# A change to a kernel

A Trainium2 kernel in raw Bass. Each change is traced through the code before it is run; then its result is given, and at the end why.

## The inputs

From the reference program:

~~~python
D_MODEL = 1024
BATCH = 1
SEQ = 512
DEPTH = 1
DEC_BATCH = 8
DEC_SEQ = 4
PAST_LEN = 2048
PAGE_SIZE = 128
HEAD_DIM = 64
HEADS_PER_GROUP = 8
DIL_GROUPS = ((128, 1), (512, 4), (2048, 16))
N_DIL = len(DIL_GROUPS)
N_ATTN_HEADS = N_DIL * HEADS_PER_GROUP
ATTN_WIDTH = N_ATTN_HEADS * HEAD_DIM
ATTN_OUT = HEADS_PER_GROUP * HEAD_DIM
ROT_DIM = HEAD_DIM // 4
ROPE_THETA = 500000.0
QUERY_BLOCK = 128
CONV_WIDTH = D_MODEL
CONV_K = 3
N_EXPERT_GROUPS = 4
EXPERTS_PER_GROUP = 4
TOP_K_IN_GROUP = 2
D_EXPERT = 512
RMS_EPS = 1e-6
IN_COLS = 3 * CONV_WIDTH + 3 * ATTN_WIDTH + 2 * D_MODEL
kernel_name = 'hybrid_conv_dilattn_hmoe_step'
~~~

The reference program's inputs, by name, type and shape:

~~~text
x_prompt: float32 [1, 512, 1024]
x_sample: float32 [8, 4, 1024]
cache_k1: float32 [1, 8, 128, 8, 64]
cache_v1: float32 [1, 8, 128, 8, 64]
cache_k2: float32 [1, 8, 512, 8, 64]
cache_v2: float32 [1, 8, 512, 8, 64]
cache_k3: float32 [1, 8, 2048, 8, 64]
cache_v3: float32 [1, 8, 2048, 8, 64]
state_conv: float32 [1, 8, 2, 1024]
c_prompt: float32 [1, 1024]
c_sample: float32 [8, 1024]
norm1_g: float32 [1, 1024]
norm2_g: float32 [1, 1024]
normf_g: float32 [1024]
w_ada: float32 [1, 1024, 6144]
b_ada: float32 [1, 6144]
w_in: float32 [1, 1024, 9728]
conv_w: float32 [1, 3, 1024]
w_conv_out: float32 [1, 1024, 1024]
w_attn_out: float32 [1, 512, 1024]
w_o: float32 [1, 1024, 1024]
w_rg: float32 [1, 1024, 4]
b_rg: float32 [1, 4]
w_re: float32 [1, 1024, 16]
b_re: float32 [1, 16]
w1: float32 [1, 4, 4, 1024, 512]
w3: float32 [1, 4, 4, 1024, 512]
w2: float32 [1, 4, 4, 512, 1024]
~~~

## The kernel

This version passes the check below. Parts that the changes do not touch are left out, as marked.

~~~python
from contextlib import ExitStack
import concourse.bass as bass
from concourse import mybir
F32 = mybir.dt.float32
F32R = mybir.dt.float32r
BF16 = mybir.dt.bfloat16
U16 = mybir.dt.uint16
I32 = mybir.dt.int32
ALU = mybir.AluOpType
ACT = mybir.ActivationFunctionType
AX = mybir.AxisListType
P = 128
D = 1024
KC = D // P
SEQ = 512
DEC_B, DEC_T = 8, 4
NS = DEC_B * DEC_T
NT = SEQ + NS
HALF = NT // 2
TILES = SEQ // P
HD = 64
HEADS = 8
GROUPS = 3
AC = HEADS * HD // P
WINDOWS = (128, 512, 2048)
SCALE = HD ** -0.5
EPS = 1e-6
NEG = -3.0e38
NE, DE = 16, 512
FC = DE // P
TS = 96
MAX_TILES = NE + (2 * NT) // TS
MAX_PAIRS = (MAX_TILES + 1) // 2
XTILES = 2 * MAX_PAIRS + 1
TABLE = 32
COUNT_STEPS = -(-NT // TS) - 1
COL_Q = 3 * D
COL_GC = COL_Q + 3 * GROUPS * AC * P
COL_GA = COL_GC + D
B_P = 9 * AC
A_P = 3 * KC
C_P = 4 * KC
D_P = KC
A0, C0 = B_P, B_P + A_P
D0 = C0 + C_P
N_P = D0 + D_P
RING = 4
LEAD = 3
BLOCK = 512
ADA_FIRST = (0, 2, 1, 3)
ADA_MID = (4, 5, 6, 7, 8, 9, 10, 11)
ADA_AT = {4 * i + 3: nb for i, nb in enumerate(ADA_MID)}
SLOTS_B = 2 * 9
UNIT_SLOTS = 4
DEC_G0 = 2 * 46
UNITS = TILES
KEYS_P = SEQ + 2 * P
KEYS_S = 2 * SEQ + P + GROUPS * NS
ROT = 8
XA_AT = {3: (0,), 4: (1,), 5: (2, 3), 6: (4, 5), 7: (6,)}
XA_BANK = (7, 5, 6, 0, 1, 7, 5, 6)
def _build(nc, x_prompt, x_sample, cache_k1, cache_v1, cache_k2, cache_v2, cache_k3, cache_v3,
# ... lines 63 to 70 left out
    x_rows = nc.dram_tensor("x_rows", [XTILES * TS, D], F32, kind="Internal").ap()
# ... lines 72 to 74 left out
    class Region:
        def __init__(self, at):
            self.at = at
        def __call__(self, name, shape, dt=F32):
            n = 2 if dt in (BF16, U16) else 4
            for s in shape[1:]:
                n *= s
            t = nc.alloc_sbuf_tensor_at(name, shape, dt, offset=self.at)
            self.at += -(-n // 32) * 32
            assert self.at <= top, (name, self.at, top)
            return t
    keep = Region(base)
    ident = keep("ident", [P, P])
    small = keep("small", [P, 96])
    fold = keep("fold", [P, 32])
    cT = keep("cT", [P, KC, 32])
    stT = keep("stT", [P, KC, 2 * DEC_B])
    modT = keep("modT", [P, 6 * KC, 9])
    mrow = keep("mrow", [P, BLOCK])
    A1 = keep("A1", [P, KC, 9])
    A2 = keep("A2", [P, KC, 9])
    last2 = keep("last2", [P, KC, 2 + 2 * DEC_B])
    stat = keep("stat", [P, 8])
    rstd = keep("rstd", [P, 8])
    oT_at = keep.at
    oT = keep("oT", [P, AC, NT])
    yb_at = keep.at
    adar = Region(yb_at)("adar", [P, RING, 2, BLOCK])
    yb = keep("yb", [P, KC, NT])
    hHi = keep("hHi", [P, KC, NT], F32R)
    hraw = Region(keep.at)("hraw", [P, KC, NT])
    hLo = keep("hLo", [P, KC, NT], F32R)
    wraw_at = keep.at
    wraw = keep("wraw", [P, RING, KC, P])
    whi = keep("whi", [P, RING, KC, P], F32R)
    wlo = keep("wlo", [P, RING, KC, P], F32R)
    c_region = keep.at
    QB = keep("QB", [P, GROUPS, AC, DEC_B, NS])
    kTn = keep("kTn", [P, GROUPS, AC, NS])
    Vn = keep("Vn", [GROUPS * NS, AC, P])
    r = Region(oT_at)
    junk = r("junk", [P, D])
    ctok = r("ctok", [9, D])
    assert r.at <= yb_at
    r = Region(c_region)
    adarD = r("adarD", [P, RING, 2, BLOCK])
    xt = r("xt", [P, TILES + 1, D])
# ... lines 122 to 126 left out
    first_rings = (adar, adarB, adarC, adarD)
    r = Region(keep.at)
    ropec = r("ropec", [P, NT])
    ropes = r("ropes", [P, NT])
# ... lines 131 to 204 left out
    cst = r("cst", [P, 96])
    sqp = r("sqp", [P, TILES + 1, KC])
    sqj = r("sqj", [P, TILES + 1, P], BF16)
    slotf = r("slotf", [P, 2, 5])
# ... lines 209 to 211 left out
    brb = r("brb", [P, 2, 20])
    r = Region(h2_at)
    h2 = r("h2", [P, TILES + 1, D])
    lg_at = r.at
    lg = r("lg", [P, 5, 20])
# ... lines 217 to 221 left out
    ends = r("ends", [P, 7, NE])
    upto = Region(r.at)("upto", [P, NE, NE])
    cmpt = r("cmpt", [1, TABLE, NE])
    eidf = r("eidf", [1, TABLE + 16])
    tab = r("tab", [1, TABLE + 4], I32)
    assert r.at <= toks_at
    r = Region(oT_at)
    e13 = r("e13", [P, 2, 2, KC, DE])
    e1, e3 = e13[:, :, 0], e13[:, :, 1]
    e2_at = r.at
    xa = Region(wraw_at - (TILES + 1) * D * 4)("xa", [P, TILES + 1, D])
    lgr = Region(wraw_at)("lgr", [P, NT])
    e2 = r("e2", [P, 2, FC, D])
    h2T_at = r.at
    xg = r("xg", [TS, 2, D])
    xgT = r("xgT", [P, 2, KC, TS])
    sil = r("sil", [P, 2, FC, TS])
    hid_at = r.at
    hid = r("hid", [P, 2, FC, TS])
    hidLo = Region(hid_at)("hidLo", [P, 2, FC, TS], F32R)
    yev = r("yev", [TS, 2, D])
    assert r.at <= x2_at
    e2Lo = Region(e2_at)("e2Lo", [P, 2, FC, D], F32R)
    r = Region(h2_at)
    e2Hi = r("e2Hi", [P, FC, D], F32R)
    hidHi = r("hidHi", [P, FC, TS], F32R)
    assert r.at <= lg_at
    r = Region(h2T_at)
    xaT = r("xaT", [P, KC, NT])
    assert r.at <= x2_at
    r = Region(oT_at)
    ya = r("ya", [P, TILES + 1, D])
    yb2 = r("yb2", [P, TILES + 1, D])
    junk3 = r("junk3", [P, D])
    psum = nc.alloc_psum_tensor("psum", [P, 8, 512], F32)
    BANK_S, BANK_O, BANK_KV, BANK_MISC = 2, 5, 6, 7
# ... lines 258 to 266 left out
    wo = w_o[0].rearrange("(k p) n -> p k n", p=P)
    w1_v = w1[0].rearrange("g e (k p) f -> (g e) p k f", p=P)
    w3_v = w3[0].rearrange("g e (k p) f -> (g e) p k f", p=P)
    w2_v = w2[0].rearrange("g e (k p) f -> (g e) p k f", p=P)
    xp_v = x_prompt[0].rearrange("(n b a) d -> a b n d", b=4, a=TILES)
    yp_v = y_prompt[0].rearrange("(n b a) d -> a b n d", b=4, a=TILES)
# ... lines 273 to 275 left out
    def ada_source(nb, j):
        return wada[:, 2 * j:2 * j + 2, BLOCK * nb:BLOCK * nb + BLOCK]
    def piece_source(m):
        if m < A0:
            c, j = divmod(m, 9)
            g, kv = divmod(j, 3)
            col = COL_Q + GROUPS * AC * P * kv + AC * P * g + P * c
            return win[:, :, col:col + P]
        if m < C0:
            f, j = divmod(m - A0, 3)
            return win[:, :, D * j + P * f:D * j + P * f + P]
        assert m >= D0
        return wo[:, :, P * (m - D0):P * (m - D0) + P]
    def branch_source(j, cols):
        if j == 0:
            return wco[:, :, cols], wraw[:, 0]
        if j == 2:
            return wao[:, :, cols], wraw[:, 2, 0:AC]
        return (wgc if j == 1 else wga)[:, :, cols], wraw[:, j]
    kn_rows = nc.dram_tensor("kn_rows", [GROUPS, NS, AC * P], F32, kind="Internal").ap()
    vn_rows = nc.dram_tensor("vn_rows", [GROUPS, NS, AC * P], F32, kind="Internal").ap()
    SHIFTS = []
# ... lines 298 to 311 left out
    SHIFTS_AB = len(SHIFTS)
    ZERO_AT = list(range(RING, RING + 36, 4))
    ZERO_N = len(ZERO_AT)
    parts = ((1, 0), (1, 1), (2, 0), (2, 1), (0, 0))
    kv_units = [(half, kv, g, rp) for kv in range(2) for half in range(2) for g, rp in parts]
    K_UNITS = 2 * len(parts)
    k_steps = [(w, cp) for w in range(K_UNITS) for cp in range(1 if kv_units[w][2] == 0 else 2)]
    TILE0 = {(1, 0): 0, (1, 1): 2, (2, 0): 4, (2, 1): 6, (0, 0): 8}
    NEW_COL = 9 * P
    def cache_source(w):
        half, kv, g, rp = kv_units[w]
        v = caches[g][kv][0, 4 * half:4 * half + 4]
        if g == 0:
            return v.rearrange("b n h d -> n b (h d)")
        return v.rearrange("b (n r) h d -> n b r (h d)", r=4 if g == 1 else 16)[:, :, 2 * rp:2 * rp + 2, :]
    def kv_tiles(w):
        return 1 if kv_units[w][2] == 0 else 2
# ... lines 329 to 333 left out
    EXP_AT = {slot_of["K", n_k // 2] + 1: 0, slot_of["V", K_UNITS] + 1: 1}
    NORM_AT = {i + 1: half for i, half in EXP_AT.items()}
    def unit_end(w):
        return slot_of["V", w] if w >= K_UNITS else slot_of["K", max(x for x in range(n_k) if k_steps[x][0] == w)]
    def scored_at(i):
        if i == 0 or dec_slots[i - 1][0] != "K":
            return None
        w, cp = k_steps[dec_slots[i - 1][1]]
        return w if cp == 1 or kv_units[w][2] == 0 else None
    def unit_index(w):
        m = DEC_G0 // 2 + 5 if w < 2 else (DEC_G0 + unit_end(w - 2)) // 2 + 7
        return min(m, C0 + RING - 1)
    def kind(m):
        if m < A0:
            return "qkv"[m % 3]
        return ("u", "c", "b")[(m - A0) % 3]
    def unit_at(G, slot):
        c, r_ = divmod(G - SLOTS_B, SLOTS_B)
        a, s = divmod(r_, UNIT_SLOTS)
        if s != slot or not 0 <= c < AC or a >= TILES:
            return None
        return c * UNITS + a, c, a
    with ExitStack() as ctx:
        def sem(name):
            return ctx.enter_context(nc.semaphore(name))
# ... lines 359 to 383 left out
        hi_done = sem("hi_done")
# ... lines 385 to 438 left out
        late_in = sem("late_in")
# ... lines 440 to 448 left out
        ss2_done = sem("ss2_done")
        h2_done = sem("h2_done")
        xa_done = sem("xa_done")
        xaT_pe = sem("xaT_pe")
# ... lines 453 to 458 left out
        lg_pe = sem("lg_pe")
        rt_dve = sem("rt_dve")
        rt_act = sem("rt_act")
        oh_done = sem("oh_done")
        pos_pe = sem("pos_pe")
        slot_done = sem("slot_done")
        tab_done = sem("tab_done")
        zrow_done = sem("zrow_done")
        xz_out = sem("xz_out")
        disp_out = sem("disp_out")
        xg_in = [sem("xg_in0"), sem("xg_in1")]
        e1_in = [sem("e1_in0"), sem("e1_in1")]
        e3_in = [sem("e3_in0"), sem("e3_in1")]
        e2_in = [sem("e2_in0"), sem("e2_in1")]
        xgT_pe = sem("xgT_pe")
        xgT_ev = sem("xgT_ev")
        a_pe = sem("a_pe")
        ab_pe = sem("ab_pe")
        sil_done = sem("sil_done")
        hid_done = sem("hid_done")
        ye_pe = sem("ye_pe")
# ... lines 480 to 494 left out
        def misc_before(G, part):
            n = 0
            for g in range(G + 1):
                for q in range(3):
                    if (g, q) >= (G, part):
                        return n
                    n += misc_use(g, q)
            return n
        def misc_use(G, part):
            m = G // 2
            if part == 0:
                return G % 2 == 0 and 2 <= m < B_P + 2 and kind(m - 2) in "kv"
            if part == 1:
                return G % 2 == 1 and m in ADA_AT
            return G % 2 == 0 and m - 1 in ADA_AT
        MISC = {(G, q): misc_before(G, q) for G in range(2 * C0) for q in range(3) if misc_use(G, q)}
        MISC_ALL = len(MISC)
        @block.sync
        def _(sp):
# ... lines 514 to 585 left out
            def shift_v3(b, j):
                n = (WINDOWS[2] - DEC_T) // 4
                src = cache_v3[0, b, DEC_T + j * n:DEC_T + (j + 1) * n].rearrange("b r h d -> (b r h d)")
                dst = v3_s[0, b, j * n:(j + 1) * n].rearrange("b r h d -> (b r h d)")
                sp.dma_start(dst.rearrange("(x y) -> x y", x=64), src.rearrange("(x y) -> x y", x=64))\
                    .then_inc(shift_out, 16)
# ... lines 592 to 597 left out
            for m in range(D0, N_P):
# ... lines 599 to 605 left out
                if m == N_P - 2:
                    sp.wait_ge(grp, 2 * D0)
                    sp.wait_ge(g_lo, 2 * KC)
                    sp.dma_start(x2[0:NS, TILES, :], xs_v).then_inc(xr_in, 16)
                    sp.wait_ge(wr_pad, 1)
                    sp.dma_start(wr[:, :, 0:4], w_rg[0].rearrange("(k p) n -> p k n", p=P)).then_inc(late_in, 16)
                    sp.dma_start(wr[:, :, 4:20], w_re[0].rearrange("(k p) n -> p k n", p=P)).then_inc(late_in, 16)
            sp.dma_start(tri[:, :], k_tri).then_inc(late_in, 16)
            sp.dma_start(cst[:, :], k_small).then_inc(late_in, 16)
            sp.dma_start(br[:, 0:4], b_rg.to_broadcast([P, 4])).then_inc(late_in, 16)
            sp.dma_start(br[:, 4:20], b_re.to_broadcast([P, 16])).then_inc(late_in, 16)
            sp.dma_start(e1[:, 0], w1_v[0]).then_inc(e1_in[0], 16)
            sp.dma_start(e3[:, 0], w3_v[0]).then_inc(e3_in[0], 16)
            for j in range(RING):
                shift_v3(slice(KC - 1, KC), j)
            sp.wait_ge(grp, 2 * N_P)
            sp.dma_start(e2[:, 0], w2_v[0]).then_inc(e2_in[0], 16)
            sp.dma_start(e2[:, 1], w2_v[1]).then_inc(e2_in[1], 16)
            sp.wait_ge(h2_done, TILES + 1)
            sp.dma_start(e1[:, 1], w1_v[1]).then_inc(e1_in[1], 16)
            sp.dma_start(e3[:, 1], w3_v[1]).then_inc(e3_in[1], 16)
            sp.dma_start(tokt[:, 0, :], normf_g.rearrange("(a n) -> a n", a=1).to_broadcast([P, D])).then_inc(late_in, 16)
            sp.wait_ge(disp_out, 160)
            sp.dma_start(xg[:, 0, :], x_rows[0:TS, :]).then_inc(xg_in[0], 16)
            sp.dma_start(xg[:, 1, :], x_rows[TS:2 * TS, :]).then_inc(xg_in[1], 16)
            sp.wait_ge(tab_done, 1)
            pairs = sp.value_load(tab[0:1, TABLE:TABLE + 1], min_val=NE // 2, max_val=MAX_PAIRS)
            sp.wait_ge(xgT_pe, 2)
            sp.dma_start(xg[:, 0, :], x_rows[2 * TS:3 * TS, :]).then_inc(xg_in[0], 16)
            with sp.Fori(1, pairs) as jp:
                for q in range(2):
                    e = sp.value_load(tab[0:1, bass.ds(2 * jp + q, 1)], min_val=0, max_val=NE - 1)
                    sp.wait_ge(a_pe, 2 * jp + (q - 1))
                    sp.dma_start(e1[:, q], w1_v[bass.ds(e, 1)].rearrange("e p k f -> (e p) k f")).then_inc(e1_in[q], 16)
                    sp.wait_ge(ab_pe, 2 * jp + (q + 1))
                    sp.dma_start(e3[:, q], w3_v[bass.ds(e, 1)].rearrange("e p k f -> (e p) k f")).then_inc(e3_in[q], 16)
                    sp.wait_ge(xgT_pe, 2 * jp + (q + 1))
                    sp.dma_start(xg[:, 1 - q, :], x_rows[bass.ds((2 * jp + (q + 1)) * TS, TS), :])\
                        .then_inc(xg_in[1 - q], 16)
                    sp.wait_ge(ye_pe, 4 * jp + (2 * q + 2))
                    sp.dma_start(e2[:, q], w2_v[bass.ds(e, 1)].rearrange("e p k f -> (e p) k f")).then_inc(e2_in[q], 16)
            for tt in range(TILES + 1):
                sp.wait_ge(f_y, tt + 1)
# ... lines 649 to 660 left out
        def _(pe):
# ... lines 662 to 670 left out
            def modulation(bank, ring):
                for kk in range(2):
                    for j in range(RING):
                        mm = pe.matmul(psum[NS * j:NS * j + NS, bank, :], cT[:, 2 * j + kk, :], ring[:, j, kk, :],
                                       start=(kk == 0), stop=(kk == 1))
                mm.then_inc(ada_pe, 1)
            def modulation_T(bank):
                for c in range(RING):
                    mm = pe.matmul(psum[:, bank, 16 * c:16 * c + 9], mrow[:, P * c:P * c + P], fold[:, 0:9],
                                   start=True, stop=True)
                mm.then_inc(mT_pe, 1)
            def first_modulation(i):
                pe.wait_ge(ada_in[i], 64)
                if i >= 2:
                    pe.wait_ge(mrow_done, i - 1)
                modulation(4 + i % 2, first_rings[i])
                pe.wait_ge(mrow_done, i + 1)
                if i >= 2:
                    pe.wait_ge(ada_ev, i - 1)
                modulation_T(6 + i % 2)
# ... lines 691 to 777 left out
            def keys_T(x):
                w, cp = k_steps[x]
                n = kv_tiles(w)
                pe.wait_ge(kv_in[w % 2], 16 * (w // 2 + 1))
                for i in range(2):
                    for ch in (2 * cp + i,) if n == 2 else (2 * i, 2 * i + 1):
                        for j in range(4):
                            for r_ in range(n):
                                at = 1024 * i + 256 * j + P * r_ if n == 2 else 512 * ch + P * j
                                mm = pe.transpose(turned[:, at:at + P],
                                                  kvr[:, w % 2, j, 512 * r_ + P * ch:512 * r_ + P * ch + P], ident[:, :])
                    mm.then_inc(ktr_pe, 1)
# ... lines 790 to 810 left out
            def probs_T_s(half):
                pe.wait_ge(ss_p, half + 1)
                for i in range(9):
                    mm = pe.transpose(turned[:, P * i:P * i + P], ps_[:, half, P * i:P * i + P], ident[:, :])
                    if i == 7:
                        mm.then_inc(spt_pe, 1)
                pe.transpose(turned[0:GROUPS * NS, 9 * P:10 * P], ps_[:, half, NEW_COL:NEW_COL + GROUPS * NS],
                             ident[:, :]).then_inc(spt_pe, 1)
# ... lines 819 to 832 left out
            def heads_s(half):
                pe.wait_ge(osm_done, half + 1)
                if half == 1:
                    pe.wait_ge(so_ev, 2)
                for ch in range(AC):
                    pick = ident[:, :].rearrange("p (j n) -> p j n", j=4)[:, :, 8 * ch:8 * ch + 8]
                    mm = pe.matmul(psum[:, 4, NS * ch:NS * ch + NS], osm[half][:, P * ch:P * ch + P], pick, start=True, stop=True)
                mm.then_inc(so_pe, 1)
# ... lines 841 to 895 left out
            def mixed_T(f):
                pe.wait_ge(op_done, f + 1)
                if f >= 1:
                    pe.wait_ge(x2_half, f)
                    pe.wait_ge(x2_done, f)
                for a in range(TILES):
                    pe.transpose(psum[:, 2 + f % 2, P * a:P * a + P], op[:, f % 2, P * a:P * a + P], ident[:, :])
                pe.transpose(psum[0:NS, 4, 0:P], op[:, f % 2, SEQ:NT], ident[:, :]).then_inc(opT_pe, 1)
            def rows_shift(f):
                if f == 5:
                    pe.wait_ge(late_in, 96)
                    for kk in range(2):
                        for j in range(RING):
# ... lines 909 to 957 left out
            def router(kk, bank, at, cols):
                for j in range(RING):
                    k = 4 * kk + j
                    mm = pe.matmul(psum[NS * j:NS * j + NS, bank, at:at + cols.stop - cols.start], wr[:, k, :],
                                   xaT[:, k, cols], start=(kk == 0), stop=(kk == 1))
                return mm
# ... lines 964 to 971 left out
            for tt in range(TILES + 1):
                n = P if tt < TILES else NS
                pe.wait_ge(lr_ev, 1 if tt < TILES else 2)
                mm = pe.matmul(psum[0:n, 2, 32 * tt:32 * tt + 20], lgr[:, P * tt:P * tt + n], fold[:, 0:20],
                               start=True, stop=True)
            mm.then_inc(lg_pe, 1)
# ... lines 978 to 983 left out
                              chosen[0:kk, s, :], start=(s == 0), stop=(s == tt))
            for s in range(TILES + 1):
                kk = P if s < TILES else NS
                mm = pe.matmul(psum[:, 6, 0:16], ones_b[0:kk, :], chosen[0:kk, s, :],
                               start=(s == 0), stop=(s == TILES))
            mm.then_inc(pos_pe, 1)
            pe.wait_ge(tab_done, 1)
            pairs = pe.value_load(tab[0:1, TABLE:TABLE + 1], min_val=NE // 2, max_val=MAX_PAIRS)
            pe.sem_inc(ab_pe, 2)
            pe.sem_inc(ye_pe, 4)
            pe.sem_inc(xgT_pe, 1)
            def rows_T(slot):
                for k in range(KC):
                    mm = pe.transpose(psum[:, k // 4, TS * (k % 4):TS * (k % 4) + TS],
                                      xg[:, slot, P * k:P * k + P], ident[0:TS, 0:TS])
                mm.then_inc(xgT_pe, 1)
            pe.wait_ge(xg_in[0], 16)
            rows_T(0)
            with pe.Fori(0, pairs) as jp:
                for q in range(2):
                    pe.wait_ge(xgT_ev, 4 * jp + (2 * q + 2))
                    pe.wait_ge(hid_done, 2 * jp + (q + 1))
                    for w, bank, landed, done in ((e1, 2 + q, e1_in, a_pe), (e3, 4 + q, e3_in, ab_pe)):
                        pe.wait_ge(landed[q], 16 * jp + 16)
                        for fc in range(FC):
                            for k in range(KC):
                                mm = pe.matmul(psum[:, bank, TS * fc:TS * fc + TS], w[:, q, k, P * fc:P * fc + P],
                                               xgT[:, q, k, :], start=(k == 0), stop=(k == KC - 1))
                        mm.then_inc(done, 1)
                    pe.wait_ge(xg_in[1 - q], 16 * jp + 16 + 16 * q)
                    rows_T(1 - q)
                    pe.wait_ge(hid_done, 2 * jp + (q + 3))
                    pe.wait_ge(ye_ev0, 2 * jp + (q + 1))
# ... lines 1017 to 1030 left out
        def _(act):
# ... lines 1032 to 1048 left out
            def x_columns(tt):
                n = P if tt < TILES else NS
                act.wait_ge(xT_pe, tt + 1)
                act.activation(xT[:, 4:8, P * tt:P * tt + n],
                               psum[:, 2 * (tt % 2) + 1, :].rearrange("p (k n) -> p k n", n=P)[:, :, 0:n],
                               ACT.Copy).then_inc(xT_ev[1], 1)
# ... lines 1055 to 1060 left out
            def split_hi(m, slot, count, pe_groups):
                act.wait_ge(raw_in[slot], count)
                if pe_groups is not None:
                    act.wait_ge(grp, pe_groups)
                act.activation(whi[:, slot], wraw[:, slot], ACT.Copy).then_inc(hi_done, 1)
            def split_hi_at(m):
                split_hi(m, m % RING, 16 * (m // RING + 1), 2 * (m - RING + 1) if m >= RING else None)
# ... lines 1068 to 1097 left out
            for G in range(2 * C0):
# ... lines 1099 to 1130 left out
                if kind(m) in "qkvu":
                    act.wait_ge(grp, G + 1)
                    if kind(m) in "qk":
                        R = 4 * (m // 3) + 2 * (m % 3) + t
# ... lines 1135 to 1172 left out
            def channels(k):
                act.wait_ge(xaT_pe, k + 1)
                act.activation(xaT[:, k, 0:SEQ], psum[:, XA_BANK[k], :], ACT.Copy).then_inc(xaT_act, 1)
# ... lines 1176 to 1195 left out
            act.wait_ge(lr_pe, 1)
            act.activation(lgr[:, 0:SEQ], psum[:, 3, :], ACT.Copy).then_inc(lr_ev, 1)
            act.wait_ge(lr_pe, 2)
            act.activation(lgr[:, SEQ:NT], psum[:, 4, 256:256 + NS], ACT.Copy).then_inc(lr_ev, 1)
            act.wait_ge(rt_dve, 1)
            act.activation(rt[:, 1], rt[:, 0], ACT.Exp).then_inc(rt_act, 1)
            act.wait_ge(rt_dve, 2)
            act.activation(rs1[:, 0], rs1[:, 11], ACT.Exp).then_inc(rt_act, 1)
            act.wait_ge(tab_done, 1)
            pairs = act.value_load(tab[0:1, TABLE:TABLE + 1], min_val=NE // 2, max_val=MAX_PAIRS)
            act.sem_inc(ye_ev0, 1)
            act.sem_inc(ye_out[0], 16)
            act.sem_inc(ye_out[1], 16)
            with act.Fori(0, pairs) as jp:
                for q in range(2):
                    act.wait_ge(a_pe, 2 * jp + (q + 1))
                    act.wait_ge(hid_done, 2 * jp + (q + 1))
                    act.activation(sil[:, q].rearrange("p f n -> p (f n)"), psum[:, 2 + q, 0:FC * TS],
                                   ACT.Silu).then_inc(sil_done, 1)
                    act.wait_ge(e2_in[q], 16 * jp + 16)
                    act.wait_ge(ye_pe, 4 * jp + (2 * q + 4))
                    for n in range(2):
                        cols = slice(512 * n, 512 * n + 512)
                        act.activation(e2Hi[:, :, cols], e2[:, q, :, cols], ACT.Copy).then_inc(hi_done, 1)
                    act.wait_ge(ye_pe, 4 * jp + (2 * q + 5))
                    act.wait_ge(ye_out[q], 16 * jp + 16)
# ... lines 1222 to 1225 left out
            def first_choice(tt):
                n = P if tt < TILES else NS
                act.wait_ge(yg_in[tt], 32)
                act.activation(ya[0:n, tt], ya[0:n, tt], ACT.Copy, scale=cw[0:n, 0, tt:tt + 1]).then_inc(ya_done, 1)
# ... lines 1230 to 1247 left out
        def _(dve):
            local = [0]
            def own(ins):
                local[0] += 1
                ins.then_inc(dve_local, 1)
                dve.wait_ge(dve_local, local[0])
# ... lines 1254 to 1257 left out
            dve.wait_ge(first_T, 1)
            dve.tensor_copy(small[:, 0:88], psum[:, 0, 0:88]).then_inc(first_ev, 1)
            dve.wait_ge(first_T, 2)
            dve.tensor_copy(cT[:, :, 0:9], psum[:, 1, 0:128].rearrange("p (k n) -> p k n", n=16)[:, :, 0:9])\
# ... lines 1262 to 1265 left out
            def split_lo(slot, count):
                dve.wait_ge(hi_done, count)
                dve.tensor_tensor(wlo[:, slot], wraw[:, slot], whi[:, slot].bitcast(F32), ALU.subtract)\
                   .then_inc(lo_done, 1)
            def modulation_rows(i, bank):
                dve.wait_ge(ada_pe, i + 1)
                if i >= 1:
                    dve.wait_ge(mT_pe, i)
                dve.tensor_copy(mrow[:, :], psum[:, bank, :]).then_inc(mrow_done, 1)
            def modulation_columns(i, blk, bank):
                dve.wait_ge(mT_pe, i + 1)
                return dve.tensor_tensor(modT[:, 4 * blk:4 * blk + 4, :],
                                         psum[:, bank, 0:64].rearrange("p (k n) -> p k n", n=16)[:, :, 0:9],
                                         small[:, 4 * blk:4 * blk + 4].unsqueeze(2).to_broadcast([P, 4, 9]), ALU.add)
            def first_modulation(i):
                modulation_rows(i, 4 + i % 2)
                modulation_columns(i, ADA_FIRST[i], 6 + i % 2).then_inc(ada_ev, 1)
# ... lines 1283 to 1301 left out
            def modulated_lo(half):
                dve.wait_ge(hsam_done, half + 1)
                dve.wait_ge(hhi_done, 5 * half + 5)
                for k in range(4 * half, 4 * half + 4):
                    dve.wait_ge(hraw_done, k + 1)
                    dve.tensor_tensor(hLo[:, k, :], hraw[:, k, :], hHi[:, k, :].bitcast(F32), ALU.subtract)\
                       .then_inc(hlo_done, 1)
# ... lines 1309 to 1329 left out
            def rope_add(G):
                m, t = divmod(G, 2)
                c, j = divmod(m, 9)
                g, kv = divmod(j, 3)
                R = 4 * (m // 3) + 2 * kv + t
                dve.wait_ge(rot_done, 2 * R + 2)
                if c >= 2:
                    dve.wait_ge(s_pe, UNITS * (c - 1))
                    dve.wait_ge(kn_pe, 2 * GROUPS * (c - 1))
                    dve.wait_ge(qb_done, 3 * GROUPS * (c - 1))
                dve.tensor_tensor((kT if kv else qT)[:, c % 2, g, HALF * t:HALF * t + HALF], t1[:, t, :],
                                  shb[:, t, :], ALU.add).then_inc(rope_done, 1)
            def conv(f, part):
                w = [small[:, 64 + KC * j + f:65 + KC * j + f] for j in range(3)]
                def tap(dst, src, j):
                    own(dve.scalar_tensor_tensor(dst, src, w[j], dst, ALU.mult, ALU.add))
# ... lines 1346 to 1363 left out
            def conv_prompt(tap):
                tap(yv[:, 32:P], cu[:, 3 * P:SEQ - 32], 1)
                tap(yv[:, 1:32], cu[:, SEQ - 32:SEQ - 1], 1)
                tap(yv[:, 2 * P:SEQ], cu[:, 0:2 * P], 0)
                y2 = yv[:, 0:2 * P].rearrange("p (a n) -> p a n", n=P)
                c2 = cu[:, 2 * P:SEQ].rearrange("p (a n) -> p a n", n=P)
                tap(y2[:, :, 32:P], c2[:, :, 0:P - 32], 0)
                tap(y2[:, :, 1:32], c2[:, :, P - 32:P - 1], 0)
            def normalise(half):
                dve.wait_ge(ss_exp, half + 1)
                own(dve.reciprocal(sst[:, half, 3:4], sst[:, half, 2:3]))
                dve.tensor_scalar(ps_[:, half], ps_[:, half], sst[:, half, 3:4], None, ALU.mult).then_inc(ss_p, 1)
# ... lines 1376 to 1414 left out
            SWAP = [i + 8 if i < 8 else i - 8 if i < 16 else i for i in range(32)]
            for G in range(2 * C0):
# ... lines 1417 to 1481 left out
                if kind(m) in "qk":
                    R = 4 * (m // 3) + 2 * (m % 3) + t
# ... lines 1484 to 1541 left out
            def residual(f):
                if f == 0:
                    dve.wait_ge(xr_in, 16 * 9)
                dve.wait_ge(opT_pe, f + 1)
                if f == 0:
                    own(dve.memset(sqp[:, :, :], 1.0))
                cols = slice(P * f, P * f + P)
                dve.tensor_tensor(x2[:, 0:TILES, cols], psum[:, 2 + f % 2, :].rearrange("p (a n) -> p a n", n=P),
                                  x2[:, 0:TILES, cols], ALU.add).then_inc(x2_half, 1)
                dve.tensor_tensor(x2[0:NS, TILES, cols], psum[0:NS, 4, 0:P], x2[0:NS, TILES, cols], ALU.add)\
                   .then_inc(x2_done, 1)
            def scaled(f):
                cols = slice(P * f, P * f + P)
                dve.wait_ge(x2_half, f + 1)
                dve.wait_ge(x2_done, f + 1)
                dve.tensor_tensor(xa[:, 0:TILES, cols], x2[:, 0:TILES, cols],
                                  tokt[:, 0, cols].unsqueeze(1).to_broadcast([P, TILES, P]), ALU.mult)
                dve.tensor_tensor(xa[0:NS, TILES, cols], x2[0:NS, TILES, cols], toks[:, 0, cols], ALU.mult)\
                   .then_inc(xa_done, 1)
            for m in range(D0, N_P):
# ... lines 1562 to 1605 left out
                if f == 5:
                    dve.wait_ge(shw_pe, 1)
                    dve.tensor_copy(shx[:, 0:P], psum[:, 7, 0:1].to_broadcast([P, P])).then_inc(shw_ev, 1)
                    dve.tensor_copy(shx[:, P:P + NS].rearrange("p (b q) -> p b q", q=DEC_T),
                                    psum[:, 7, 1:9].unsqueeze(2).to_broadcast([P, DEC_B, DEC_T])).then_inc(shw_ev, 1)
                if f == 6:
                    dve.wait_ge(late_in, 96)
                    dve.wait_ge(shw_pe, 2)
                    dve.tensor_tensor(brb[:, 0], psum[:, 7, 32:52], br[:, :], ALU.add).then_inc(shw_ev, 1)
# ... lines 1615 to 1638 left out
            def normed(tt):
                n = P if tt < TILES else NS
                dve.scalar_tensor_tensor(h2[0:n, tt, :], xa[0:n, tt, :], rstd[0:n, tt:tt + 1],
                                         (tokt if tt < TILES else toks)[0:n, 1, :], ALU.mult, ALU.add).then_inc(h2_done, 1)
            normed(0)
            dve.wait_ge(lg_pe, 1)
# ... lines 1645 to 1653 left out
            def first_best(values, diff, best, mark, pick, key):
                own(dve.tensor_reduce(rs1[:, best], values, AX.X, ALU.max))
                own(dve.tensor_tensor(rt[:, diff], values, rs1[:, best].unsqueeze(2).to_broadcast(tok4), ALU.subtract))
                own(dve.scalar_tensor_tensor(rt[:, mark], rt[:, diff], 0.0, rev, ALU.is_equal, ALU.mult))
                own(dve.tensor_reduce(rs1[:, key], rt[:, mark], AX.X, ALU.max))
                own(dve.tensor_tensor(rt[:, pick], rt[:, mark], rs1[:, key].unsqueeze(2).to_broadcast(tok4),
                                      ALU.is_equal))
# ... lines 1661 to 1672 left out
            for r_ in range(2):
                own(dve.tensor_tensor(onehot[:, r_].rearrange("p t (g e) -> p t g e", g=4),
                                      rt[:, 3].unsqueeze(3).to_broadcast(tok16),
                                      rt[:, 8 if r_ == 0 else 13].unsqueeze(2).to_broadcast(tok16), ALU.mult))
            dve.tensor_tensor(chosen[:, :, :], onehot[:, 0], onehot[:, 1], ALU.add).then_inc(oh_done, 1)
            normed(1)
            dve.wait_ge(pos_pe, 1)
            own(dve.tensor_tensor(cmp6[:, :, :], psum[:, 6, 0:16].unsqueeze(2).to_broadcast([P, NE, COUNT_STEPS]),
                                  cst[:, 8:8 + COUNT_STEPS].unsqueeze(1).to_broadcast([P, NE, COUNT_STEPS]), ALU.is_gt))
            own(dve.tensor_reduce(ends[:, 0], cmp6[:, :, :], AX.X, ALU.add))
            own(dve.tensor_tensor(upto[:, :, :], upto[:, :, :], ends[:, 0].unsqueeze(1).to_broadcast([P, NE, NE]),
                                  ALU.mult))
            own(dve.tensor_reduce(ends[:, 4], upto[:, :, :], AX.X, ALU.add))
            own(dve.tensor_tensor(ends[:, 5], ends[:, 4], ends[:, 0], ALU.subtract))
            own(dve.tensor_tensor(ends[:, 5], ends[:, 5], cst[:, 64:64 + NE], ALU.add))
            before = psum[:, 5, 0:80].rearrange("p (t n) -> p t n", n=16)
            own(dve.scalar_tensor_tensor(onehot[:, 3], before, float(TS), ends[:, 5].unsqueeze(1).to_broadcast([P, 5, NE]),
                                         ALU.is_ge, ALU.mult))
            own(dve.tensor_tensor(onehot[:, 3], onehot[:, 3], cst[:, 80:80 + NE].unsqueeze(1).to_broadcast([P, 5, NE]),
                                  ALU.add))
            own(dve.scalar_tensor_tensor(onehot[:, 3], onehot[:, 3], float(TS), before, ALU.mult, ALU.add))
            for r_ in range(2):
                own(dve.tensor_tensor(onehot[:, r_], onehot[:, r_], onehot[:, 3], ALU.mult))
            own(dve.tensor_reduce(slotf[:, :, :], onehot[:, 0:2], AX.X, ALU.add))
            own(dve.tensor_copy(sloti[:, :, :], slotf[:, :, :]))
            dve.sem_inc(slot_done, 1)
            for tt in range(2, TILES + 1):
                normed(tt)
            shape = [1, TABLE, NE]
            own(dve.tensor_tensor(cmpt[:, :, :], ends[0:1, 4].unsqueeze(1).to_broadcast(shape),
                                  cst[0:1, 32:32 + TABLE].unsqueeze(2).to_broadcast(shape), ALU.is_le))
            own(dve.tensor_reduce(eidf[:, 0:TABLE], cmpt[:, :, :], AX.X, ALU.add))
            own(dve.tensor_scalar(eidf[:, 0:TABLE], eidf[:, 0:TABLE], float(NE - 1), None, ALU.min))
            own(dve.tensor_tensor(eidf[:, 0:NE], eidf[:, 0:NE], cst[0:1, 80:80 + NE], ALU.add))
            own(dve.tensor_copy(tab[:, 0:TABLE], eidf[:, 0:TABLE]))
            more = MAX_PAIRS - NE // 2
            own(dve.tensor_tensor(eidf[:, 32:32 + more], ends[0:1, 4, NE - 1:NE].to_broadcast([1, more]),
                                  cst[0:1, 16:16 + more], ALU.is_gt))
            own(dve.tensor_reduce(eidf[:, 47:48], eidf[:, 32:32 + more], AX.X, ALU.add))
            own(dve.tensor_scalar(eidf[:, 47:48], eidf[:, 47:48], float(NE // 2), None, ALU.add))
            own(dve.tensor_copy(tab[:, TABLE:TABLE + 1], eidf[:, 47:48]))
            dve.sem_inc(tab_done, 1)
            dve.wait_ge(rt_act, 1)
            own(dve.tensor_reduce(rs1[:, 5], rt[:, 1], AX.X, ALU.add))
# ... lines 1717 to 1722 left out
            pairs = dve.value_load(tab[0:1, TABLE:TABLE + 1], min_val=NE // 2, max_val=MAX_PAIRS)
            dve.sem_inc(hid_done, 2)
            dve.sem_inc(ye_ev1, 1)
            def rows_T_copy(slot):
                dve.tensor_copy(xgT[:, slot, 0:4, :].rearrange("p k n -> p (k n)"), psum[:, 0, 0:4 * TS])\
                   .then_inc(xgT_ev, 1)
                dve.tensor_copy(xgT[:, slot, 4:8, :].rearrange("p k n -> p (k n)"), psum[:, 1, 0:4 * TS])\
                   .then_inc(xgT_ev, 1)
            dve.wait_ge(xgT_pe, 2)
            rows_T_copy(0)
            dve.wait_ge(bcT_ev, 6)
            with dve.Fori(0, pairs) as jp:
                for q in range(2):
                    for n in range(2):
                        cols = slice(512 * n, 512 * n + 512)
                        dve.wait_ge(hi_done, 4 * jp + (N_P + 2 * q + n + 1))
                        dve.tensor_tensor(e2Lo[:, q, :, cols], e2[:, q, :, cols], e2Hi[:, :, cols].bitcast(F32),
                                          ALU.subtract).then_inc(lo_done, 1)
                    dve.wait_ge(sil_done, 2 * jp + (q + 1))
# ... lines 1742 to 1750 left out
                    dve.tensor_tensor(hidLo[:, q].rearrange("p f n -> p (f n)"), h_q, hi.bitcast(F32),
                                      ALU.subtract).then_inc(g_lo, 1)
                    dve.wait_ge(xgT_pe, 2 * jp + (q + 3))
                    rows_T_copy(1 - q)
                    dve.wait_ge(ye_pe, 4 * jp + (2 * q + 6))
                    dve.wait_ge(ye_out[q], 16 * jp + 16)
                    dve.tensor_copy(yev[:, q, 512:1024], psum[0:TS, 7, :]).then_inc(ye_ev1, 1)
            dve.wait_ge(late_in, 112)
            for tt in range(TILES + 2):
                a = tt - 1
                m = P if a < TILES else NS
                if tt <= TILES:
                    n = P if tt < TILES else NS
                    tab_ = tokt if tt < TILES else toks
# ... lines 1765 to 1780 left out
        def _(pool):
# ... lines 1782 to 1787 left out
            def store(g, kv, c, src, done):
                lo = 24 if g == 0 else 0
                for b in range(4):
                    pool.dma_start(prompt_v[g][kv][b][:, :, P * c:P * c + P], src[32 * b + lo:32 * b + 32])\
                        .then_inc(done, 16)
            rotated = 0
            for G in range(2 * B_P + 8):
                m, t = divmod(G, 2)
                if m < B_P and kind(m) in "qk":
                    R = 4 * (m // 3) + 2 * (m % 3) + t
# ... lines 1798 to 1849 left out
            for r_ in range(2):
                for tt in range(TILES + 1):
                    n = P if tt < TILES else NS
                    pool.wait_ge(h2_done, tt + 1)
                    pool.indirect_dma_start(x_rows, bass.IndirectOffsetOnAxis(sloti[0:n, r_, tt:tt + 1], 0),
                                            h2[0:n, tt, :], None).then_inc(disp_out, 16)
            pool.wait_ge(tab_done, 1)
            pairs = pool.value_load(tab[0:1, TABLE:TABLE + 1], min_val=NE // 2, max_val=MAX_PAIRS)
            for k in range(2):
                pool.wait_ge(ye_out[k], 16 * pairs + 16)
                pool.sem_inc(all_stored, 1)
            for tt in range(TILES + 1):
                n = P if tt < TILES else NS
                for r_, dst in enumerate((ya, yb2)):
                    pool.indirect_dma_start(dst[0:n, tt], None, y_rows,
                                            bass.IndirectOffsetOnAxis(sloti[0:n, r_, tt:tt + 1], 0))\
                        .then_inc(yg_in[tt], 16)
            pool.wait_ge(late_in, 112)
            for tt in range(TILES + 1):
                n = P if tt < TILES else NS
                pool.wait_ge(xn_done, TILES + 2 + tt)
                pool.tensor_tensor(x2[0:n, tt, :], x2[0:n, tt, :], tokt[0:n, 0, :], ALU.mult).then_inc(f_y, 1)
_INS = ['x_prompt', 'x_sample', 'cache_k1', 'cache_v1', 'cache_k2', 'cache_v2', 'cache_k3', 'cache_v3', 'state_conv',
        'c_prompt', 'c_sample', 'norm1_g', 'norm2_g', 'normf_g', 'w_ada', 'b_ada', 'w_in', 'conv_w', 'w_conv_out',
        'w_attn_out', 'w_o', 'w_rg', 'b_rg', 'w_re', 'b_re', 'w1', 'w3', 'w2']
def _kv(b, rows):
    return (1, b, rows, HEADS, HD)
_OUTS = [(1, SEQ, D), (DEC_B, DEC_T, D)] \
    + [_kv(1, min(w, SEQ)) for w in WINDOWS for _ in range(2)] + [(1, 1, 2, D)] \
    + [_kv(DEC_B, w) for w in WINDOWS for _ in range(2)] + [(1, DEC_B, 2, D)]
def _constants():
    import numpy as np
    col = np.arange(SEQ)
    time = 16 * (col % 32) + 4 * (col // 32 % 4) + col // P
    pos = np.concatenate([time, 2048 + np.arange(NS) % DEC_T]).astype(np.float32)
    freq = np.power(np.float32(500000.0), -np.arange(ROT, dtype=np.float32) / np.float32(ROT)).astype(np.float32)
    ang = (pos[:, None] * freq[None, :]).astype(np.float32).astype(np.float64)
    ropec = np.ones((P, NT), np.float32)
    ropes = np.zeros((P, NT), np.float32)
    for h in range(2):
        for i in range(ROT):
# ... lines 1891 to 1895 left out
    for a in range(TILES):
# ... lines 1897 to 1900 left out
        for g, dil in ((1, 4), (2, 16)):
            view = maskp[:, a, SEQ + P * (g - 1):SEQ + P * g]
            view[(back >= 0) & (back % dil == 0) & (back <= WINDOWS[g])] = 0
    masks = np.full((P, 2, KEYS_S), off, np.float32)
    part = np.arange(P)
    j, q = part // NS, part % DEC_T
    row = np.arange(P)
    for half in range(2):
        m = masks[:, half]
# ... lines 1910 to 1912 left out
        m[:, 8 * P:9 * P][row[None, :] >= q[:, None]] = 0
        new = np.arange(NS)
        own = (new // DEC_T)[None, :] == 4 * half + j[:, None]
        for g in range(GROUPS):
            ok = own & ((new % DEC_T)[None, :] <= q[:, None] if g == 0 else (new % DEC_T)[None, :] == q[:, None])
            m[:, 9 * P + NS * g:9 * P + NS * g + NS][ok] = 0
    small = np.zeros((P, 96), np.float32)
    small[:, 0:4] = [4, 3, 2, 1]
    small[:, 8:8 + COUNT_STEPS] = TS * np.arange(1, COUNT_STEPS + 1)
    small[:, 16:32] = 2 * np.arange(16)
    small[:, 32:32 + TABLE] = np.arange(TABLE) - NE
    small[:, 64:64 + NE] = NE - 1 - np.arange(NE)
    small[:, 80:80 + NE] = np.arange(NE)
    bf = lambda a: (np.ascontiguousarray(a).view(np.uint32) >> 16).astype(np.uint16)
    return {
        "k_ident": np.eye(P, dtype=np.float32), "k_tri": np.triu(np.ones((P, P), np.float32), 1),
        "k_small": small, "k_ropec": ropec, "k_ropes": ropes, "k_maskp": bf(maskp), "k_masks": bf(masks),
    }
def kernel(**inputs):
    import numpy as _np
# ... lines 1933 to 1938 left out
    for name, a in {**given, **_constants()}.items():
        arrays[f"in_{name}_dram"] = a
        args.append(nc.dram_tensor(f"in_{name}_dram", a.shape, _mybir.dt.from_np(a.dtype), kind="ExternalInput").ap())
    for i, shape in enumerate(_OUTS):
        args.append(nc.dram_tensor(f"out_{i}_dram", shape, _mybir.dt.float32, kind="ExternalOutput").ap())
# ... lines 1944 to 1947 left out
~~~

## The check

Each version is built for the chip and then run in the instruction-level simulator with its race detector on. The run must end, and the outputs must be finite and agree with the reference within bounds. A version can fail by a data race, a semaphore race, a deadlock, NaN or inf, wrong values, a read of memory that it has not written, or a refusal by the build. The simulator fills memory that was never written with NaN and refuses most reads of bytes that still belong to an earlier tile.

## Change 1, to the kernel above

~~~diff
--- before.py
+++ after.py
@@ -104,7 +104,6 @@
     hHi = keep("hHi", [P, KC, NT], F32R)
     hraw = Region(keep.at)("hraw", [P, KC, NT])
     hLo = keep("hLo", [P, KC, NT], F32R)
-    wraw_at = keep.at
     wraw = keep("wraw", [P, RING, KC, P])
     whi = keep("whi", [P, RING, KC, P], F32R)
     wlo = keep("wlo", [P, RING, KC, P], F32R)
@@ -229,8 +228,7 @@
     e13 = r("e13", [P, 2, 2, KC, DE])
     e1, e3 = e13[:, :, 0], e13[:, :, 1]
     e2_at = r.at
-    xa = Region(wraw_at - (TILES + 1) * D * 4)("xa", [P, TILES + 1, D])
-    lgr = Region(wraw_at)("lgr", [P, NT])
+    xa = Region(oT_at + 3 * KC * DE * 4)("xa", [P, TILES + 1, D])
     e2 = r("e2", [P, 2, FC, D])
     h2T_at = r.at
     xg = r("xg", [TS, 2, D])
@@ -248,6 +246,10 @@
     assert r.at <= lg_at
     r = Region(h2T_at)
     xaT = r("xaT", [P, KC, NT])
+    lgr = r("lgr", [P, NT])
+    iota = r("iota", [P, TS])
+    first = r("first", [P, TILES + 1, TS])
+    lowest = r("lowest", [P, TILES + 1])
     assert r.at <= x2_at
     r = Region(oT_at)
     ya = r("ya", [P, TILES + 1, D])
@@ -462,6 +464,7 @@
         oh_done = sem("oh_done")
         pos_pe = sem("pos_pe")
         slot_done = sem("slot_done")
+        sel_done = sem("sel_done")
         tab_done = sem("tab_done")
         zrow_done = sem("zrow_done")
         xz_out = sem("xz_out")
@@ -611,23 +614,23 @@
                     sp.dma_start(wr[:, :, 0:4], w_rg[0].rearrange("(k p) n -> p k n", p=P)).then_inc(late_in, 16)
                     sp.dma_start(wr[:, :, 4:20], w_re[0].rearrange("(k p) n -> p k n", p=P)).then_inc(late_in, 16)
             sp.dma_start(tri[:, :], k_tri).then_inc(late_in, 16)
-            sp.dma_start(cst[:, :], k_small).then_inc(late_in, 16)
+            sp.dma_start(cst[:, :], k_small[:, 0:96]).then_inc(late_in, 16)
             sp.dma_start(br[:, 0:4], b_rg.to_broadcast([P, 4])).then_inc(late_in, 16)
             sp.dma_start(br[:, 4:20], b_re.to_broadcast([P, 16])).then_inc(late_in, 16)
             sp.dma_start(e1[:, 0], w1_v[0]).then_inc(e1_in[0], 16)
             sp.dma_start(e3[:, 0], w3_v[0]).then_inc(e3_in[0], 16)
+            sp.dma_start(e1[:, 1], w1_v[1]).then_inc(e1_in[1], 16)
             for j in range(RING):
                 shift_v3(slice(KC - 1, KC), j)
             sp.wait_ge(grp, 2 * N_P)
-            sp.dma_start(e2[:, 0], w2_v[0]).then_inc(e2_in[0], 16)
+            sp.dma_start(iota[:, :], k_small[:, 96:96 + TS]).then_inc(late_in, 16)
             sp.dma_start(e2[:, 1], w2_v[1]).then_inc(e2_in[1], 16)
             sp.wait_ge(h2_done, TILES + 1)
-            sp.dma_start(e1[:, 1], w1_v[1]).then_inc(e1_in[1], 16)
+            sp.dma_start(e2[:, 0], w2_v[0]).then_inc(e2_in[0], 16)
+            sp.wait_ge(disp_out, 160)
+            sp.dma_start(xg[:, 1, :], x_rows[TS:2 * TS, :]).then_inc(xg_in[1], 16)
             sp.dma_start(e3[:, 1], w3_v[1]).then_inc(e3_in[1], 16)
             sp.dma_start(tokt[:, 0, :], normf_g.rearrange("(a n) -> a n", a=1).to_broadcast([P, D])).then_inc(late_in, 16)
-            sp.wait_ge(disp_out, 160)
-            sp.dma_start(xg[:, 0, :], x_rows[0:TS, :]).then_inc(xg_in[0], 16)
-            sp.dma_start(xg[:, 1, :], x_rows[TS:2 * TS, :]).then_inc(xg_in[1], 16)
             sp.wait_ge(tab_done, 1)
             pairs = sp.value_load(tab[0:1, TABLE:TABLE + 1], min_val=NE // 2, max_val=MAX_PAIRS)
             sp.wait_ge(xgT_pe, 2)
@@ -987,6 +990,15 @@
                 mm = pe.matmul(psum[:, 6, 0:16], ones_b[0:kk, :], chosen[0:kk, s, :],
                                start=(s == 0), stop=(s == TILES))
             mm.then_inc(pos_pe, 1)
+            pe.wait_ge(sel_done, 1)
+            for tt in range(TILES + 1):
+                n = P if tt < TILES else NS
+                pe.wait_ge(h2_done, tt + 1)
+                for k in range(KC):
+                    mm = pe.matmul(psum[:, k, 0:TS], h2[0:n, tt, P * k:P * k + P], first[0:n, tt, :], start=(tt == 0),
+                                   stop=(tt == TILES))
+            mm.then_inc(xgT_pe, 1)
+            pe.sem_inc(xg_in[0], 16)
             pe.wait_ge(tab_done, 1)
             pairs = pe.value_load(tab[0:1, TABLE:TABLE + 1], min_val=NE // 2, max_val=MAX_PAIRS)
             pe.sem_inc(ab_pe, 2)
@@ -997,8 +1009,6 @@
                     mm = pe.transpose(psum[:, k // 4, TS * (k % 4):TS * (k % 4) + TS],
                                       xg[:, slot, P * k:P * k + P], ident[0:TS, 0:TS])
                 mm.then_inc(xgT_pe, 1)
-            pe.wait_ge(xg_in[0], 16)
-            rows_T(0)
             with pe.Fori(0, pairs) as jp:
                 for q in range(2):
                     pe.wait_ge(xgT_ev, 4 * jp + (2 * q + 2))
@@ -1696,6 +1706,11 @@
             own(dve.tensor_reduce(slotf[:, :, :], onehot[:, 0:2], AX.X, ALU.add))
             own(dve.tensor_copy(sloti[:, :, :], slotf[:, :, :]))
             dve.sem_inc(slot_done, 1)
+            dve.wait_ge(late_in, 112)
+            own(dve.tensor_tensor(lowest[:, :], slotf[:, 0], slotf[:, 1], ALU.min))
+            dve.tensor_tensor(first[:, :, :], iota[:, :].unsqueeze(1).to_broadcast([P, TILES + 1, TS]),
+                              lowest[:, :].unsqueeze(2).to_broadcast([P, TILES + 1, TS]), ALU.is_equal)\
+               .then_inc(sel_done, 1)
             for tt in range(2, TILES + 1):
                 normed(tt)
             shape = [1, TABLE, NE]
@@ -1729,7 +1744,8 @@
                 dve.tensor_copy(xgT[:, slot, 4:8, :].rearrange("p k n -> p (k n)"), psum[:, 1, 0:4 * TS])\
                    .then_inc(xgT_ev, 1)
             dve.wait_ge(xgT_pe, 2)
-            rows_T_copy(0)
+            for n in range(2):
+                dve.tensor_copy(xgT[:, 0, 4 * n:4 * n + 4, :], psum[:, 4 * n:4 * n + 4, 0:TS]).then_inc(xgT_ev, 1)
             dve.wait_ge(bcT_ev, 6)
             with dve.Fori(0, pairs) as jp:
                 for q in range(2):
@@ -1755,7 +1771,7 @@
                     dve.wait_ge(ye_pe, 4 * jp + (2 * q + 6))
                     dve.wait_ge(ye_out[q], 16 * jp + 16)
                     dve.tensor_copy(yev[:, q, 512:1024], psum[0:TS, 7, :]).then_inc(ye_ev1, 1)
-            dve.wait_ge(late_in, 112)
+            dve.wait_ge(late_in, 128)
             for tt in range(TILES + 2):
                 a = tt - 1
                 m = P if a < TILES else NS
@@ -1864,7 +1880,7 @@
                     pool.indirect_dma_start(dst[0:n, tt], None, y_rows,
                                             bass.IndirectOffsetOnAxis(sloti[0:n, r_, tt:tt + 1], 0))\
                         .then_inc(yg_in[tt], 16)
-            pool.wait_ge(late_in, 112)
+            pool.wait_ge(late_in, 128)
             for tt in range(TILES + 1):
                 n = P if tt < TILES else NS
                 pool.wait_ge(xn_done, TILES + 2 + tt)
@@ -1916,13 +1932,14 @@
         for g in range(GROUPS):
             ok = own & ((new % DEC_T)[None, :] <= q[:, None] if g == 0 else (new % DEC_T)[None, :] == q[:, None])
             m[:, 9 * P + NS * g:9 * P + NS * g + NS][ok] = 0
-    small = np.zeros((P, 96), np.float32)
+    small = np.zeros((P, 96 + TS), np.float32)
     small[:, 0:4] = [4, 3, 2, 1]
     small[:, 8:8 + COUNT_STEPS] = TS * np.arange(1, COUNT_STEPS + 1)
     small[:, 16:32] = 2 * np.arange(16)
     small[:, 32:32 + TABLE] = np.arange(TABLE) - NE
     small[:, 64:64 + NE] = NE - 1 - np.arange(NE)
     small[:, 80:80 + NE] = np.arange(NE)
+    small[:, 96:96 + TS] = np.arange(TS)
     bf = lambda a: (np.ascontiguousarray(a).view(np.uint32) >> 16).astype(np.uint16)
     return {
         "k_ident": np.eye(P, dtype=np.float32), "k_tri": np.triu(np.ones((P, P), np.float32), 1),
~~~

### Trace

1. The hunks, in order.
- `wraw_at` is dropped. `xa` moves to `oT_at + 3*KC*DE*4`, and `lgr` leaves `wraw_at`.
- `lgr`, `iota`, `first` and `lowest` are laid after `xaT` in the region from `h2T_at`.
- Semaphore `sel_done` is new.
- sp: `cst` loads columns 0:96. `e1[:, 1]` is loaded earlier, `iota` is loaded after `grp`, and `e2[:, 0]` goes after `h2_done`. `e3[:, 1]` goes after `disp_out`, and the load of `xg[:, 0]` from `x_rows[0:TS]` is gone.
- PE: 40 selection matmuls go into banks 0..7, columns 0:96, followed by `sem_inc(xg_in[0], 16)`. The wait on `xg_in[0]` and `rows_T(0)` are gone.
- DVE: it builds `lowest` and `first`, and copies `xgT[:, 0]` from eight banks. Later `late_in` waits become 128 on DVE and Pool.
- `k_small` grows to 192 columns.

2. Addresses, relative to `oT_at`.
- `oT` takes 8704 bytes, and `yb`, `hHi` and `hLo` take 17408 each, so `wraw` is at 60928, `whi` at 77312, `wlo` at 93696.
- `e13` is 65536 bytes. `e1[0]` is at 0, `e3[0]` at 16384, `e1[1]` at 32768, `e3[1]` at 49152.
- `e2[0]` is at 65536, `e2[1]` at 81920, and `h2T_at` is 98304.
- The new `xa` is 49152..69632. It covers `e3[1]`, the first 4096 bytes of `e2[0]`, and `wraw` from 60928 to 69632.

3. Can a weight load now overwrite `xa`? `e1[1]` ends at 49152, where `xa` begins. `e2[0]` comes after `sp.wait_ge(h2_done, TILES + 1)`, and `e3[1]` comes after that and `disp_out`. `e2[1]` starts at 81920. Those closures hold.

4. Can `scaled(f)` overwrite live `wraw`? Tile 3 of `xa` starts at 61440 in ring slot 0, and tile 4 starts at 65536 in slot 1. The last pieces there are 96 and 97. With `LEAD = 3` their splits could be complete before `scaled(0)`, but the calls are in left-out lines, so this stays open and no fault is claimed. Likewise the printed lines do not show what else may occupy 32768..40448 when `e1[1]` is loaded, or 117888..118272 when `iota` is loaded.

5. Space and overlays past `h2T_at`.
- `xaT` ends at 115712, `lgr` at 117888, `iota` at 118272, `first` at 120192, `lowest` at 120224.
- The existing list through `yev` ends at 98304 + 8192 + 6144 + 3072 + 3072 + 8192 = 126976 and already satisfied `<= x2_at`, so the new assertion holds.
- `hid` (115712..118784) and `yev` overlay the new buffers. Their first loop writes come through `sil_done` or `ye_pe`, behind `a_pe`, which the PE produces after the selection matmuls. TensorE matmuls complete in program order, so these overlays close.

6. Selection values. For expert e, a position below 96 gives slot 96e + position. An overflow slot goes to tile 16 or later. A token's two experts differ, so at most one of its slots is below 96, and it is the smaller. `is_equal` against 0..95 gives one row per occupied slot and zeros for padding. The product is `h2.T @ first`, shape [128, 96], with K = 128 four times and then 32. Unused rows of tile 4 are cut by `0:n`. Values close.

7. PSUM. Each k owns a bank, and `start=(tt == 0)` clears only that bank. DVE has read banks 5 and 6 before `sel_done`. Bank 2 was read for the logits, and `lr_ev` covers banks 3 and 4. The new DVE copies read four banks each and write SBUF. The first e1 matmul, into bank 2, waits `xgT_ev` 2, so both copies are complete. The visible uses close.

8. Counts.
- `late_in` has six DMAs (96), then `iota` (112), then `tokt` (128). `tokt` is issued only after all five `h2_done`. DVE makes tiles 2..4 after its wait for 112, so `tokt` cannot meet that wait.
- `xgT_pe` gets 1 from the last selection matmul and 1 from `sem_inc`, so 2 needs both.
- `xg_in[0]` is 16 from PE, then 32 after the sp load of tile 2. At jp=0, q=1 the wait is 16 + 16 = 32. A middle trip jp=3, q=1 wants 80: 16, 16, and three loop loads. The last trip follows the same formula.

9. Deadlock? `iota` needs only `grp >= 2*N_P`. DVE then signals `sel_done` and runs `normed(2..4)`, and PE's `h2_done` waits are met without any return from PE. No cycle appears.

10. The removed block was `pe.wait_ge(xg_in[0], 16)` with `rows_T(0)`. What did that wait carry? The sp load behind it followed `sp.wait_ge(disp_out, 160)`, that is, all ten indirect DMAs on Pool reading `h2[0:n, tt, :]`. So every PE matmul of the loop used to follow the completion of those reads. Now the first tile's rows come behind `sel_done` and `h2_done`, and the loop behind `tab_done`, none of which carries `disp_out`.

11. Who overwrites `h2`? `r = Region(h2_at)` gives `e2Hi` [P, 4, 1024], 16384 bytes, exactly tiles 0..3 of `h2`. `hidHi` follows at 16384, in tile 4. ACT writes it with `act.activation(e2Hi[:, :, cols], e2[:, q, :, cols], ACT.Copy)`.

12. ACT's waits at jp=0, q=0, each traced.
- `tab_done` 1: from DVE, after `normed`, with no `disp_out` behind it.
- `a_pe` 1: PE needs `xgT_ev` 2 (DVE copies of the selection result), `hid_done` 1 (preloaded to 2 by DVE), and `e1_in[0]` 16 (loaded early).
- `hid_done` 1: preloaded.
- `e2_in[0]` 16: sp issues this load after `h2_done` 5, before `disp_out`.
- `ye_pe` 4: `pe.sem_inc(ye_pe, 4)`.

None of these includes `disp_out`. The next PE step that does is `pe.wait_ge(xg_in[1 - q], ...)`, after both `a_pe` and `ab_pe` are signalled, and ACT does not wait for it before writing `e2Hi` at q=0.

13. Could another edge close this? The Pool DMAs are issued after `h2_done`, and the second choice's five come after the first's. The Trainium skill's DMA page says that a DMA's ordering for a kernel author is its completion semaphore; only the full count shows that it has finished. `disp_out` is awaited in printed lines only by sp, just before `xg[:, 1, :]`. The left-out DVE lines 1717-1722 and the `bcT_ev` wait could hide an edge, but nothing printed suggests one tied to `disp_out`. The h2 reads by the scatter DMAs and the `e2Hi` write are therefore unordered. PE's own read of `h2` is ordered through `a_pe`, so only the DMA reads are exposed.

14. Weighing. The certain finding is the missing edge between the dispatch scatters reading `h2` and the first `e2Hi` write over the same bytes. It exists whatever the timing, so the detector is expected to report it. If the timing were also bad, wrong expert rows would be scattered. The placements in step 4 are only possible faults, of the same class. The forecast is a data race.

Verdict before the run: it fails with a data race (chance of passing: 10 in 100).

### Result

The version failed with a data race.

~~~text
RaceCondition: Single-core race (core 0)
WRITE(e2Hi_168) without proper synchronization with prior op READ(h2_146) that updates disp_out to 96, but this WRITE only waited on disp_out >= 0. The prior op is SDMA packets on SWDGE queue 0 (qPoolDynamic) engines 0,1,2,3,4,5,6,7,8,9,10,11,12,13,14,15 (#124 on engine 0).
Prior Instruction I-10216 :  PL DMACopy out=[dt.float32@x_rows_set:[[1024, 2784], [1, 1024]]] in=[dt.float32@h2_146_set:[[5120, 128], [1, 1024]], dt.int32@sloti_142_set+5:[[10, 128], [1, 1]], R[Pool_last_index_10214]] queue=qPoolDynamic mode=Copy oob_is_err=True cce_op=AluOpType.bypass single_packet=False ant_dge_precooked=False  update:S[disp_out]+=16
Current Instruction I-7657 : ACT Activation wait:S[ye_pe]>=R[Activation_tmp_7654] out=[dt.float32r@e2Hi_168_set:[[4096, 128], [1024, 4], [1, 512]]] in=[dt.float32@e2_160_set:[[8192, 128], [1024, 4], [1, 512]], 0, 1, 0] func=ActivationFunctionType.Copy  update:S[hi_done]++1
~~~

## Trying a fix

Step 13 found this edge missing. The READ(h2_146) that raises disp_out to 96 is Pool's sixth scatter, r_=1, tt=0; I-7657 is ACT's e2Hi copy. ACT needs disp_out at 160, placed before its loop, so hidHi over tile 4 is covered too, through hi_done.

~~~diff
--- before.py
+++ after.py
@@ -1214,4 +1214,5 @@
             act.wait_ge(tab_done, 1)
             pairs = act.value_load(tab[0:1, TABLE:TABLE + 1], min_val=NE // 2, max_val=MAX_PAIRS)
+            act.wait_ge(disp_out, 160)
             act.sem_inc(ye_ev0, 1)
             act.sem_inc(ye_out[0], 16)
~~~

All ten scatters complete before ACT enters the loop, so no e2Hi write can meet their reads of h2. The DVE work behind hi_done inherits the order. The scatters need nothing from ACT's loop, and formerly ACT already depended on them through PE, so no deadlock or count change follows. The remaining risk is a second race later in the loop or in unprinted overlays, hidden until now; the run had already reached the first e2Hi write. Chance of passing: 86 in 100.

The patched version passed the check.

The run confirms that `act.wait_ge(disp_out, 160)` orders the `e2Hi` writes after all ten scatters, and it shows no second fault; the patched version was not run on a chip. The patch cures the fault and keeps the change. It gives up overlap of the scatters with the first `Silu`, which the same wait directly above the `e2Hi` copies would keep. That `hidHi` is covered through `hi_done` guesses at its left-out writer.

## Why change 1 failed

The rule rests on the DMA page of the Trainium skill: an engine's write over bytes that a DMA reads is ordered after the read by a wait on the DMA's full completion count, made by that engine or passed on to it through other waits. Before the change, that count reached ACT through sp's load of `xg[:, 0, :]`, PE's `rows_T(0)`, the DVE copies and the first `a_pe`. With the first tile taken from `h2`, `pe.sem_inc(xg_in[0], 16)` stands in for the load and carries no `disp_out`.

A chip would be exposed too: a late scatter could read weights instead of rows into `x_rows` (not run).

The trace in hindsight. Steps 10 to 12 decided it, and they hold: the removed wait carried `disp_out`, `e2Hi` lies over `h2`, and none of ACT's first waits brings it back. The recounted addresses (60928, 49152 to 69632, 126976), `late_in` 96, 112, 128, and `xg_in[0]` 80 at `jp` 3 all agree.

Step 4 left the `xa` overlay on `wraw` and the early `e1[:, 1]` and `iota` loads open because lines are left out. The patched version keeps those placements and passes, which settles them for the simulator only. Step 13 allowed for a hidden edge in the left-out DVE lines; the message's `disp_out >= 0` shows there was none.

To carry over. When a tile is computed on chip instead of reloaded from DRAM, list what the removed load's wait carried to later writers of overlaid buffers. Here nothing else showed, before the first `e2Hi` write, that the scatters had finished reading `h2`.
